# A change to a kernel

A Trainium2 kernel in Tile for eight cores. Each change is traced through the code before it is run; then its result is given, and at the end why.

## The inputs

From the reference program:

~~~python
D_MODEL = 1024
BATCH = 1
SEQ = 512
DEPTH = 1
N_META = 16
D_MIX = 2 * D_MODEL
EPS = 1e-6
HG_WIDTH = D_MIX // 2
HG_DK = 128
HG_HEADS = HG_WIDTH // 128
HG_DV = HG_WIDTH // HG_HEADS
HG_KEY = HG_HEADS * HG_DK
HG_CHUNK = 16
M2_WIDTH = D_MIX - HG_WIDTH
M2_HEADDIM = 64
M2_HEADS = M2_WIDTH // M2_HEADDIM
M2_STATE = 128
M2_GROUPS = 2
M2_HPG = M2_HEADS // M2_GROUPS
M2_GN = M2_GROUPS * M2_STATE
M2_XBC = M2_WIDTH + 2 * M2_GN
M2_CONV = 4
M2_CHUNK = 64
DT_MIN = 1e-3
DT_MAX = 1e-1
D_FF = 2816
FFN_CONV = 3
PROJ_SIZES = (HG_KEY, HG_KEY, HG_WIDTH, HG_WIDTH, M2_WIDTH, M2_XBC, M2_HEADS)
D_PROJ = sum(PROJ_SIZES)
PROJ_SPLITS = tuple(int(v) for v in np.cumsum(PROJ_SIZES)[:-1])
kernel_name = 'hybrid_hgrn2_mamba2_convffn'
_drawn_inputs = setup_float32
def setup_float32(seed: int = 0) -> dict:
    key = jax.random.key(0)
    ks = jax.random.split(key, 20)
    f32 = jnp.float32
    def nrm(k, shape, scale):
        return scale * jax.random.normal(k, shape, f32)
    def gain(k, shape):
        return 1.0 + 0.05 * jax.random.normal(k, shape, f32)
    dt0 = jnp.exp(jax.random.uniform(ks[8], (DEPTH, M2_HEADS), f32,
                                     minval=math.log(DT_MIN), maxval=math.log(DT_MAX)))
    dt_bias = dt0 + jnp.log(-jnp.expm1(-dt0))
    a_log = jnp.log(jax.random.uniform(ks[9], (DEPTH, M2_HEADS), f32, minval=1.0, maxval=16.0))
    return {
        'x': nrm(ks[0], (BATCH, SEQ, D_MODEL), 1.0),
        'meta_tokens': nrm(ks[1], (N_META, D_MODEL), 1.0),
        'norm1_w': gain(ks[2], (DEPTH, D_MODEL)),
        'w_in': nrm(ks[3], (DEPTH, D_MODEL, D_PROJ), D_MODEL ** -0.5),
        'hg_lb_logits': nrm(ks[4], (DEPTH + 1, HG_KEY), 0.1),
        'hg_norm_w': gain(ks[5], (DEPTH, HG_WIDTH)),
        'm2_conv_w': nrm(ks[6], (DEPTH, M2_CONV, M2_XBC), M2_CONV ** -0.5),
        'm2_conv_b': nrm(ks[7], (DEPTH, M2_XBC), 0.02),
        'm2_dt_bias': dt_bias,
        'm2_a_log': a_log,
        'm2_d': gain(ks[10], (DEPTH, M2_HEADS)),
        'm2_norm_w': gain(ks[11], (DEPTH, M2_WIDTH)),
        'w_out': nrm(ks[12], (DEPTH, D_MIX, D_MODEL), D_MIX ** -0.5),
        'norm2_w': gain(ks[13], (DEPTH, D_MODEL)),
        'ffn_w_up': nrm(ks[14], (DEPTH, D_MODEL, 2 * D_FF), D_MODEL ** -0.5),
        'ffn_conv_w': nrm(ks[15], (DEPTH, FFN_CONV, 2 * D_FF), FFN_CONV ** -0.5),
        'ffn_conv_b': nrm(ks[16], (DEPTH, 2 * D_FF), 0.02),
        'ffn_w_down': nrm(ks[17], (DEPTH, D_FF, D_MODEL), D_FF ** -0.5),
        'final_norm_w': gain(ks[18], (D_MODEL,)),
    }
def setup_float32(seed=0):
    import zlib
    import numpy as np
    out = dict(_drawn_inputs(seed))
    spreads = {}
    factors = {'hg_lb_logits': 8.0,
     'hg_norm_w': 3.04,
     'm2_conv_b': 3.345,
     'm2_d': 2.7,
     'ffn_conv_b': 4.606}
    for name, (base, spread) in spreads.items():
        noise = np.random.default_rng([zlib.crc32(name.encode()), seed]).standard_normal(out[name].shape)
        drawn = base * np.exp(spread * noise) if base else spread * noise
        out[name] = jnp.asarray(drawn.astype(out[name].dtype))
    for name, factor in factors.items():
        out[name] = (out[name] * factor).astype(out[name].dtype)
    return out
def setup_inputs():
    return {k: jnp.asarray(v).astype(jnp.bfloat16) for k, v in setup_float32(0).items()}
~~~

## The kernel

This version passes the check below.

~~~python
from concourse import bass, mybir
BF = mybir.dt.bfloat16
F32 = mybir.dt.float32
ACT = mybir.ActivationFunctionType
ALU = mybir.AluOpType
EPS = 1e-6
LN64 = 44.3614195558365
ALL = ("core_a", "core_b", "hbm")
def input_shard_spec():
    return {
        "hg_lb_logits": (None, ALL),
        "hg_norm_w": (None, ALL),
        "m2_dt_bias": (None, ALL),
        "m2_a_log": (None, ALL),
        "m2_d": (None, ALL),
        "w_out": (None, None, ALL),
        "norm2_w": (None, ALL),
        "ffn_w_down": (None, None, ALL),
        "final_norm_w": (ALL,),
    }
def kernel(tc, ins, outs):
    nc = tc.nc
    out = outs[0]
    V, S, G, PE, SP = nc.vector, nc.scalar, nc.gpsimd, nc.tensor, nc.sync
    S.preload_act_table_set("natural_log_exp_and_others")
    pid = SP.partition_id()
    grp = SP.snap(pid // 4)
    NB = 4
    WARM0, WARMA, WARMW, WARM2 = 14, 3, 0, 8
    ONES2 = 1.0019378662109375
    with tc.sbuf_pool(name="sb", bufs=1) as pool, tc.sbuf_pool(name="tm", bufs=2) as tpool, \
            tc.psum_pool(name="ps", bufs=4) as pp:
        def sb(shape, dt, name):
            return pool.tile(shape, dt, name=name)
        ONE = ("junk", "a1", "rg", "rgb", "r2", "r2b", "fs", "D", "E", "xn", "darep", "hn_", "ms_", "Eo",
               "yj", "hsq", "osq", "ort", "og", "cs")
        def tmp(shape, dt, name):
            base, _, blk = name.rpartition("_")
            meta = blk == "m"
            return tpool.tile(shape, dt, name=name, tag=base + ("m" if meta else ""),
                              bufs=1 if (meta or base in ONE) else 4 if base == "lh" else 2)
        def ps(free, dt=F32, tag="b"):
            t = pp.tile([128, 512] if dt == F32 else [128, 1024], dt, name="bank" + tag, tag=tag)
            return t
        xcat = pool.tile([128, NB, 1024], BF, name="xcat", tag="big")
        xm = sb([16, 1024], BF, "xm")
        wcat = sb([128, 8, 1026], BF, "wcat")
        w_in = ins["w_in"][0]
        R = sb([64, 128], BF, "R")
        R0 = sb([16, 128], BF, "R0")
        V.memset(R0[:], 0.0)
        R2 = sb([32, 128], BF, "R2")
        V.memset(R[:], 0.0)
        V.memset(R2[:], 0.0)
        def wload(dst, n, col):
            SP.dma_start(out=wcat[:, :, dst:dst + n],
                         in_=w_in[:, bass.ds(col, n)].rearrange("(j p) c -> p j c", p=128))
        S.dma_start(out=R0[0:8, :], in_=ins["norm1_w"][0].rearrange("(j c) -> j c", c=128))
        S.dma_start(out=R0[8:10, :], in_=ins["hg_lb_logits"][:, :])
        for b in range(NB):
            SP.dma_start(out=xcat[:, b, :], in_=ins["x"][0, b * 128:(b + 1) * 128, :])
            if b == 0:
                SP.dma_start(out=xm[:], in_=ins["meta_tokens"][:, :])
        dtb = sb([128, 2], BF, "dtb")
        alog = sb([128, 2], BF, "alog")
        dcol = sb([128, 1], BF, "dcol")
        wload(0, 128, 1024 + pid * 128)
        wload(1024, 2, 6656 + pid * 2)
        wload(896, 128, 2048 + pid * 128)
        for c, cc0 in enumerate((pid * 128, 1024 + grp * 128, 1280 + grp * 128)):
            SP.dma_start(out=R[12 + 4 * c:16 + 4 * c, :], in_=ins["m2_conv_w"][0, :, bass.ds(cc0, 128)])
            SP.dma_start(out=R[24 + c:25 + c, :], in_=ins["m2_conv_b"][:, bass.ds(cc0, 128)])
        wload(128, 128, pid * 128)
        wload(512, 128, 5120 + pid * 128)
        wload(640, 128, 6144 + grp * 128)
        wload(768, 128, 6400 + grp * 128)
        wload(384, 128, 4096 + pid * 128)
        wload(256, 128, 3072 + pid * 128)
        xs = sb([128, NB, 128], BF, "xs")
        xms = sb([16, 128], BF, "xms")
        SP.dma_start(out=xs[:], in_=ins["x"][0, :, bass.ds(pid * 128, 128)].rearrange("(b p) c -> p b c", p=128))
        SP.dma_start(out=xms[:], in_=ins["meta_tokens"][:, bass.ds(pid * 128, 128)])
        wo = sb([128, 16, 128], BF, "wo")
        SP.dma_start(out=wo[:], in_=ins["w_out"][0].rearrange("(j p) c -> p j c", p=128))
        for hf in range(2):
            fbase = hf * 2816 + pid * 352
            for i in range(3):
                for k in range(3):
                    r0 = hf * 9 + k * 3 + i
                    SP.dma_start(out=R2[r0:r0 + 1, 0:118], in_=ins["ffn_conv_w"][0, k:k + 1, bass.ds(fbase + 117 * i, 118)])
        wu = sb([128, 8, 704], BF, "wu")
        for hf in range(2):
            SP.dma_start(out=wu[:, :, hf * 352:hf * 352 + 352],
                         in_=ins["ffn_w_up"][0, :, bass.ds(hf * 2816 + pid * 352, 352)].rearrange("(j p) c -> p j c", p=128))
        wd = sb([128, 8, 3, 128], BF, "wd")
        wdr = ins["ffn_w_down"][0].rearrange("(r q) c -> q r c", q=352)
        for i in range(3):
            SP.dma_start(out=wd[0:118, :, i, :], in_=wdr[117 * i:117 * i + 118, :, :])
        fw = sb([128, 128], BF, "fw")
        SP.dma_start(out=fw[:], in_=ins["final_norm_w"][:].partition_broadcast(128))
        ident = sb([128, 128], BF, "ident")
        onesf = sb([128, 128], F32, "onesf")
        T1 = sb([128, 128], F32, "T1")
        Tst = sb([128, 128], F32, "Tst")
        mask = sb([128, 128], BF, "mask")
        o128 = sb([128, 128], BF, "o128")
        onec = sb([128, 1], BF, "onec")
        oner = sb([1, 128], BF, "oner")
        gsel = sb([8, 2, 128], BF, "gsel")
        c1024 = sb([8, 128], BF, "c1024")
        epsc = sb([128, 1], F32, "epsc")
        nl64 = sb([128, 1], F32, "nl64")
        p64 = sb([128, 1], F32, "p64")
        G.memset(onesf[:], 1.0)
        G.memset(ident[:], 0.0)
        G.affine_select(out=ident[:], in_=ident[:], compare_op=ALU.not_equal, fill=1.0, base=0,
                        pattern=[[-1, 128]], channel_multiplier=1)
        G.affine_select(out=T1[:], in_=onesf[:], compare_op=ALU.is_ge, fill=0.0, base=0,
                        pattern=[[1, 128]], channel_multiplier=-1)
        G.affine_select(out=Tst[:], in_=onesf[:], compare_op=ALU.is_gt, fill=0.0, base=0,
                        pattern=[[-1, 128]], channel_multiplier=1)
        G.tensor_copy(mask[:], T1[:])
        Tsb = sb([128, 128], BF, "Tsb")
        G.tensor_copy(Tsb[:], Tst[:])
        G.memset(o128[:], 1.0 / 128)
        G.memset(onec[:], 1.0)
        G.memset(oner[:], 1.0)
        G.memset(c1024[:], 1.0 / 1024)
        G.memset(epsc[:], EPS)
        G.memset(nl64[:], -LN64)
        G.memset(p64[:], 2.0 ** -64)
        G.memset(gsel[:], 1.0 / 512)
        G.affine_select(out=gsel[:, 0, :], in_=gsel[:, 0, :], compare_op=ALU.is_gt, fill=0.0, base=4,
                        pattern=[[0, 128]], channel_multiplier=-1)
        G.affine_select(out=gsel[:, 1, :], in_=gsel[:, 1, :], compare_op=ALU.is_ge, fill=0.0, base=-4,
                        pattern=[[0, 128]], channel_multiplier=1)
        warm = sb([128, 512], BF, "warm")
        V.memset(warm[:], 0.0)
        wps = ps(0)
        for i in range(WARM0):
            PE.matmul(wps[:], lhsT=warm[:, 0:128], rhs=warm[:], start=True, stop=True)
        RT0 = sb([128, 16], F32, "RT0")
        rp0 = ps(0, BF)
        PE.transpose(rp0[:, 0:16], R0[:], ident[0:16, 0:16])
        V.tensor_copy(RT0[:], rp0[:, 0:16])
        dcf = sb([128, 1], F32, "dcf")
        RT = sb([128, 64], F32, "RT")
        hgnw, n2w = RT[:, 10:11], RT[:, 11:12]
        lbt = sb([128, 8], F32, "lbt")
        lb, oml, noml = lbt[:, 5:6], lbt[:, 6:7], lbt[:, 7:8]
        nega = sb([128, 2], F32, "nega")
        def setup_small():
            rp = ps(64, BF)
            PE.transpose(rp[:, 0:64], R[:], ident[0:64, 0:64])
            V.tensor_copy(RT[:], rp[:, 0:64])
            V.tensor_tensor(lbt[:, 0:1], RT0[:, 8:9], RT0[:, 9:10], ALU.max)
            V.tensor_scalar(lbt[:, 1:3], RT0[:, 8:10], lbt[:, 0:1], None, ALU.subtract)
            S.activation(lbt[:, 1:3], lbt[:, 1:3], ACT.Exp)
            V.tensor_tensor(lbt[:, 3:4], lbt[:, 1:2], lbt[:, 2:3], ALU.add)
            V.reciprocal(lbt[:, 4:5], lbt[:, 3:4])
            V.tensor_scalar(lbt[:, 5:7], lbt[:, 1:3], lbt[:, 4:5], None, ALU.mult)
            V.tensor_scalar(lbt[:, 7:8], lbt[:, 6:7], -1.0, None, ALU.mult)
            S.activation(nega[:], alog[:], ACT.Exp)
            V.tensor_scalar(nega[:], nega[:], -1.0, None, ALU.mult)
            V.tensor_copy(dcf[:], dcol[:])
            G.tensor_tensor(cdiag[:], ident[:].unsqueeze(1).to_broadcast([128, 12, 128]),
                            RT[:, 12:24].unsqueeze(2).to_broadcast([128, 12, 128]), ALU.mult)
            V.tensor_scalar(ddiag[:], ident[:], dcf[:, 0:1], None, ALU.mult)
        cdiag = sb([128, 12, 128], BF, "cdiag")
        ddiag = sb([128, 128], BF, "ddiag")
        xr = sb([128, 3, 3 + 528], BF, "xr")
        G.memset(xr[:, :, 0:3], 0.0)
        TW = [130, 128, 128, 128]
        mixt = [sb([128, 2, TW[b]], BF, f"mixt{b}") for b in range(NB)]
        mrow = [sb([1, TW[b]], BF, f"mrow{b}") for b in range(NB)]
        mixall = [sb([128, 8, 2, TW[b]], BF, f"mixall{b}") for b in range(NB)]
        mrows = [sb([8, TW[b]], BF, f"mrows{b}") for b in range(NB)]
        hpay = [sb([128, TW[b]], BF, f"hpay{b}") for b in range(NB)]
        hown = [sb([128, TW[b]], BF, f"hown{b}") for b in range(NB)]
        hrow = [sb([1, TW[b]], BF, f"hrow{b}") for b in range(NB)]
        hall = [sb([128, 8, TW[b]], BF, f"hall{b}") for b in range(NB)]
        hrows = [sb([8, TW[b]], BF, f"hrows{b}") for b in range(NB)]
        actp = [sb([118, 3, 128], BF, f"actp{b}") for b in range(NB)]
        actall = [sb([118, 8, 3, 128], BF, f"actall{b}") for b in range(NB)]
        yp = [sb([128, 65], F32, f"yp{b}") for b in range(NB)]
        yall = [sb([128, 8, 65], F32, f"yall{b}") for b in range(NB)]
        def sigmoid(psv, shape, name):
            s = tmp(shape, F32, name)
            o = tmp(shape, BF, "o" + name)
            S.activation(s[:], psv, ACT.Exp, scale=-1.0)
            S.activation(s[:], s[:], ACT.Ln, bias=p64[0:shape[0], 0:1], scale=2.0 ** -64)
            S.activation(o[:], s[:], ACT.Exp, bias=nl64[0:shape[0], 0:1], scale=-1.0)
            return o
        def rsqrt(dst, src, tmp, scale=1.0):
            n = tmp.shape[0]
            S.activation(tmp, src, ACT.Ln, bias=epsc[0:n, 0:1], scale=scale)
            S.activation(dst, tmp, ACT.Exp, scale=-0.5)
        G.dma_start(out=dtb[:], in_=ins["m2_dt_bias"][0].partition_broadcast(128))
        G.dma_start(out=alog[:], in_=ins["m2_a_log"][0].partition_broadcast(128))
        G.dma_start(out=R[10:11, :], in_=ins["hg_norm_w"][:, :])
        G.dma_start(out=R[11:12, :], in_=ins["norm2_w"][:, :])
        G.dma_start(out=R[27:35, :], in_=ins["m2_norm_w"][0].rearrange("(j c) -> j c", c=128))
        G.dma_start(out=dcol[0:64, :], in_=ins["m2_d"][0, 0:1].partition_broadcast(64))
        G.dma_start(out=dcol[64:128, :], in_=ins["m2_d"][0, 1:2].partition_broadcast(64))
        BLK = [("m", 0, 16)] + [(str(b), 16 + 128 * b, 128) for b in range(NB)]
        def phase1():
            junk = [tpool.tile([128, 1024], BF, name=f"junk{i}", tag=("hn", "ms")[i], bufs=2) for i in range(2)]
            ssq = sb([128, 5], F32, "ssq")
            rs = sb([128, 5], F32, "rs")
            V.memset(ssq[:], 1.0)
            dg = sb([128, 5, 128], BF, "dg")
            rt = sb([128, 5], F32, "rt")
            def sq(b, eng):
                if eng is S:
                    S.activation(junk[0][:], xcat[:, b, :], ACT.Square, accum_out=ssq[:, b:b + 1])
                else:
                    V.scalar_tensor_tensor(junk[1][:], xcat[:, b, :], 1.0, xcat[:, b, :], ALU.mult, ALU.mult,
                                           accum_out=ssq[:, b:b + 1])
            def rst(b, e):
                S.activation(rt[:, b:e], ssq[:, b:e], ACT.Ln, bias=epsc[:, 0:1], scale=1.0 / 1024)
                S.activation(rs[:, b:e], rt[:, b:e], ACT.Exp, scale=-0.5)
                for q in range(b, e):
                    V.tensor_scalar(dg[:, q, :], ident[:], rs[:, q:q + 1], None, ALU.mult)
            uT = pool.tile([128, 8, 528], BF, name="uT", tag="uT")
            tbs = [ps(0, tag="pb"[j % 2]) for j in range(8)]
            def tr(b):
                for j in range(8):
                    PE.matmul(tbs[j][:, b * 128:(b + 1) * 128], lhsT=xcat[:, b, j * 128:(j + 1) * 128], rhs=dg[:, b, :],
                              start=True, stop=True)
            V.scalar_tensor_tensor(junk[1][0:16, :], xm[:], 1.0, xm[:], ALU.mult, ALU.mult, accum_out=ssq[0:16, 4:5])
            sq(0, S)
            rst(0, 1)
            sq(1, V)
            tr(0)
            sq(2, S)
            sq(3, V)
            rst(1, 3)
            tr(1)
            tr(2)
            rst(3, 5)
            tr(3)
            for j in range(8):
                if j % 2 == 0:
                    S.activation(uT[:, j, 16:528], tbs[j][:], ACT.Copy, scale=RT0[:, j:j + 1])
                else:
                    V.tensor_scalar(uT[:, j, 16:528], tbs[j][:], RT0[:, j:j + 1], None, ALU.mult)
            mt = ps(0)
            for j in range(8):
                PE.matmul(mt[:, j * 16:j * 16 + 16], lhsT=xm[:, j * 128:(j + 1) * 128], rhs=dg[0:16, 4, 0:16], start=True, stop=True)
            V.tensor_tensor(uT[:, :, 0:16], mt[:, 0:128].rearrange("p (j t) -> p j t", j=8),
                            RT0[:, 0:8].unsqueeze(2).to_broadcast([128, 8, 16]), ALU.mult)
            setup_small()
            gm = ps(0)
            def proj(c0, mi):
                t = ps(0, tag="p")
                for j in range(8):
                    PE.matmul(t[:], lhsT=wcat[:, j, c0:c0 + 128], rhs=uT[:, j, 16:528], start=(j == 0), stop=(j == 7))
                for j in range(8):
                    PE.matmul(gm[:, mi * 16:mi * 16 + 16], lhsT=wcat[:, j, c0:c0 + 128], rhs=uT[:, j, 0:16],
                              start=(j == 0), stop=(j == 7))
                return t[:], gm[:, mi * 16:mi * 16 + 16]
            fx, fm = proj(0, 0)
            fsg = pool.tile([128, 528], F32, name="fsg", tag="fsg")
            S.activation(fsg[:, 16:528], fx, ACT.Exp, scale=-1.0)
            S.activation(fsg[:, 0:16], fm, ACT.Exp, scale=-1.0)
            S.activation(fsg[:], fsg[:], ACT.Ln, bias=p64[:, 0:1], scale=2.0 ** -64)
            S.activation(fsg[:], fsg[:], ACT.Exp, bias=nl64[:, 0:1], scale=-1.0)
            lf = pool.tile([128, 533], F32, name="lf", tag="lf")
            d0 = pool.tile([128, 533], F32, name="d0", tag="d0")
            G.memset(lf[:, 0:1], 0.0)
            G.memset(d0[:], 1.0)
            G.memset(d0[:, 0:1], 0.0)
            lfx = lf[:, 17:533].rearrange("p (b c) -> p b c", c=129)
            G.memset(lfx[:, :, 0:1], 0.0)
            G.memset(d0[:, 17:533].rearrange("p (b c) -> p b c", c=129)[:, :, 0:1], 0.0)
            fs4 = fsg[:, 16:528].rearrange("p (b t) -> p b t", b=4)
            S.activation(lfx[:, :, 1:129], fs4, ACT.Ln, bias=lb, scale=oml)
            S.activation(lf[:, 1:17], fsg[:, 0:16], ACT.Ln, bias=lb, scale=oml)
            vn = sb([128, 5, 128], BF, "vn")
            dtt = sb([128, 5, 2], F32, "dtt")
            G.memset(dtt[:], 0.0)
            bkA, bkB = ps(0), ps(0)
            place = [(bkA, 260), (bkA, 0), (bkA, 130), (bkB, 0), (bkB, 130)]
            for i, (nm, t0, T) in enumerate(BLK):
                bk, o = place[i]
                for j in range(8):
                    PE.matmul(bk[0:T, o:o + 130], lhsT=uT[:, j, t0:t0 + T], rhs=wcat[:, j, 896:1026], start=(j == 0), stop=(j == 7))
            for bk, s0 in ((bkA, 1), (bkB, 3)):
                w = bk[:, 0:260].rearrange("p (b c) -> p b c", c=130)
                V.tensor_copy(vn[:, s0:s0 + 2, :], w[:, :, 0:128])
                V.tensor_tensor(dtt[:, s0:s0 + 2, :], w[:, :, 128:130], dtb[:].unsqueeze(1).to_broadcast([128, 2, 2]), ALU.add)
            V.tensor_copy(vn[0:16, 0, :], bkA[0:16, 260:388])
            V.tensor_tensor(dtt[0:16, 0, :], bkA[0:16, 388:390], dtb[0:16, :], ALU.add)
            ab = sb([128, 5, 2], F32, "ab")
            S.activation(ab[:], dtt[:], ACT.Abs)
            S.activation(ab[:], ab[:], ACT.Exp, scale=-1.0)
            S.activation(ab[:], ab[:], ACT.Ln, bias=onesf[:, 0:1])
            dt2 = sb([128, 5, 2], F32, "dt2")
            V.scalar_tensor_tensor(dt2[:], dtt[:], 0.0, ab[:], ALU.max, ALU.add)
            lndt = sb([128, 5, 2], F32, "lndt")
            S.activation(lndt[:], dt2[:], ACT.Ln, bias=p64[:, 0:1])
            da = sb([128, 5, 2], F32, "da")
            G.memset(da[:], 0.0)
            V.tensor_tensor(da[:, 1:5, :], dt2[:, 1:5, :], nega[:].unsqueeze(1).to_broadcast([128, 4, 2]), ALU.mult)
            V.tensor_tensor(da[0:16, 0, :], dt2[0:16, 0, :], nega[0:16, :], ALU.mult)
            daf = da[:].rearrange("p b h -> p (b h)")
            cm = gm[:, 112:160]
            def xproj(c):
                px, pm = proj(512 + 128 * c, 2 + c)
                V.tensor_copy(xr[:, c, 19:531], px)
                V.tensor_copy(xr[:, c, 3:19], pm)
            xproj(1)
            xproj(2)
            xproj(0)
            bt = sb([128, 533], F32, "bt")
            V.tensor_tensor_scan(bt[:], d0[:], lf[:], 0.0, ALU.mult, ALU.add)
            kk = sb([128, 528], BF, "kk")
            V.tensor_scalar(kk[:], fsg[:], noml, oml, ALU.mult, ALU.add)
            btx = bt[:, 17:533].rearrange("p (b c) -> p b c", c=129)
            v = btx[:, :, 1:129]
            b0v = btx[:, :, 0:128]
            vm = bt[:, 1:17]
            Dall = pool.tile([128, 2048], F32, name="Dall", tag="big")
            D16 = Dall[:, 0:512]
            Dh = Dall[:, 512:1792].rearrange("p (l n) -> p l n", l=5)
            V.tensor_tensor(D16.rearrange("p (b n s) -> p b n s", b=4, s=16), v.rearrange("p b (n s) -> p b n s", s=16),
                            b0v.rearrange("p b (n s) -> p b n s", s=16)[:, :, :, 0:1].to_broadcast([128, 4, 8, 16]), ALU.subtract)
            E16 = sb([128, 528], BF, "E16")
            En = sb([128, 528], BF, "En")
            Esq = sb([128, 512], BF, "Esq")
            Esk = sb([128, 528], BF, "Esk")
            Eh = sb([128, 5, 256], BF, "Eh")
            S.activation(Esk[:, 0:16], vm, ACT.Exp, bias=bt[:, 16:17], scale=-1.0)
            for b in range(4):
                S.activation(Esk[:, 16 + 128 * b:144 + 128 * b], v[:, b, :], ACT.Exp, bias=btx[:, b, 128:129], scale=-1.0)
            dend = sb([128, 4], F32, "dend")
            S.activation(dend[:], btx[:, :, 128], ACT.Exp)
            S.activation(E16[:, 0:16], vm, ACT.Exp)
            S.activation(E16[:, 16:528], D16, ACT.Exp)
            S.activation(En[:, 0:16], vm, ACT.Exp, scale=-1.0)
            S.activation(En[:, 16:528], D16, ACT.Exp, scale=-1.0)
            S.activation(Esq[:].rearrange("p (b t) -> p b t", b=4), v, ACT.Exp)
            kst = Esk
            V.tensor_tensor(kst[:], kk[:], Esk[:], ALU.mult)
            ki = En
            V.tensor_tensor(ki[:], kk[:], En[:], ALU.mult)
            def lvl(ap, s):
                return ap.rearrange("p b (n h s) -> p b n h s", h=2, s=s)
            for l, (s, hh, qside) in enumerate(((16, 0, 0), (32, 0, 0), (32, 1, 1), (64, 1, 1), (64, 0, 0))):
                n = 64 // s
                o = Dh[:, l, :].rearrange("p (b n s) -> p b n s", b=4, s=s)
                vv = v.rearrange("p b (n h s) -> p b n h s", h=2, s=s)[:, :, :, hh, :]
                mm = b0v.rearrange("p b (n s) -> p b n s", s=2 * s)[:, :, :, s:s + 1].to_broadcast([128, 4, n, s])
                E_ = G if l in (0, 4) else V
                if qside:
                    E_.tensor_tensor(o, vv, mm, ALU.subtract)
                else:
                    E_.tensor_tensor(o, mm, vv, ALU.subtract)
            S.activation(Eh[:], Dh, ACT.Exp)
            L = Eh[:].rearrange("p l (b n) -> p l b n", b=4)
            def half(t, s, hh):
                return t[:, 16:528].rearrange("p (n h s) -> p n h s", h=2, s=s)[:, :, hh, :]
            def lmul(l, src, s, hh):
                V.tensor_tensor(Eh[:, l, :].rearrange("p (n s) -> p n s", s=s), half(src, s, hh),
                                Eh[:, l, :].rearrange("p (n s) -> p n s", s=s), ALU.mult)
            for l, s in ((0, 16), (1, 32), (4, 64)):
                lmul(l, kk, s, 0)
            gsm = ps(0)
            PE.matmul(gsm[:, 0:10], lhsT=Tst[:], rhs=daf, start=True, stop=True)
            PE.matmul(gsm[:, 10:20], lhsT=onesf[:], rhs=daf, start=True, stop=True)
            dex = sb([128, 20], F32, "dex")
            S.activation(dex[:], gsm[:, 0:20], ACT.Exp)
            wdt = sb([128, 10], F32, "wdt")
            V.tensor_tensor(wdt[:], dex[:, 0:10], dt2[:].rearrange("p b h -> p (b h)"), ALU.mult)
            dhl = sb([128, 2, 10], BF, "dhl")
            V.tensor_copy(dhl[:, 0, :], daf)
            V.tensor_tensor(dhl[:, 1, :], daf, dhl[:, 0, :], ALU.subtract)
            darep = sb([128, 2, 10, 64], BF, "darep")
            G.tensor_copy(darep[:], dhl[:].unsqueeze(3).to_broadcast([128, 2, 10, 64]))
            Es = sb([128, 5, 2, 128], BF, "Es")
            Eo = sb([128, 4, 128], BF, "Eo")
            for i, (nm, t0, T) in enumerate(BLK):
                lh = tmp([128, 2, 2, 128], BF, f"lh_{nm}")
                (G if i in (0, 3) else V).tensor_tensor(
                    lh[0:T, :, :, 0:T], Tsb[0:T, 0:T].unsqueeze(1).unsqueeze(1).to_broadcast([T, 2, 2, T]),
                    dhl[0:T, :, 2 * i:2 * i + 2].unsqueeze(3).to_broadcast([T, 2, 2, T]), ALU.mult)
                gp = ps(0)
                for h in range(2):
                    for z in range(2):
                        PE.matmul(gp[0:T, h * 128:h * 128 + T], lhsT=lh[0:T, z, h, 0:T], rhs=mask[0:T, 0:T], start=(z == 0), stop=(z == 1))
                if i:
                    for z in range(2):
                        PE.matmul(gp[:, 256:384], lhsT=darep[:, z, 2 * i:2 * i + 2, :].rearrange("p h c -> p (h c)"), rhs=mask[:],
                                  start=(z == 0), stop=(z == 1))
                for h in range(2):
                    S.activation(Es[0:T, i, h, 0:T], gp[0:T, h * 128:h * 128 + T], ACT.Exp, bias=lndt[0:T, i, h:h + 1])
                G.affine_select(out=Es[0:T, i, :, 0:T], in_=Es[0:T, i, :, 0:T], compare_op=ALU.is_ge, fill=0.0, base=0,
                                pattern=[[0, 2], [1, T]], channel_multiplier=-1)
                if i:
                    S.activation(Eo[:, i - 1, :], gp[:, 256:384], ACT.Exp)
            ken = sb([128, 5, 128], BF, "ken")
            ktp = ps(0, BF)
            for i, (nm, t0, T) in enumerate(BLK):
                PE.transpose(ktp[0:T, i * 128:(i + 1) * 128], kst[:, t0:t0 + T], ident[:])
            V.tensor_copy(ken[:, 1:5, :], ktp[:, 128:640].rearrange("p (b c) -> p b c", b=4))
            V.tensor_copy(ken[0:16, 0, :], ktp[0:16, 0:128])
            xbc = sb([128, 3, 528], BF, "xbc")
            def conv(c):
                cp = ps(0, tag="p")
                for k in range(4):
                    PE.matmul(cp[:], lhsT=cdiag[:, c * 4 + k, :], rhs=xr[:, c, 16 + k:528 + k], start=(k == 0), stop=(k == 3))
                for k in range(4):
                    PE.matmul(cm[:, c * 16:c * 16 + 16], lhsT=cdiag[:, c * 4 + k, :], rhs=xr[:, c, k:16 + k], start=(k == 0), stop=(k == 3))
                return cp
            def csilu(c, cp):
                S.activation(xbc[:, c, 16:528], cp[:], ACT.Silu, bias=RT[:, 24 + c:25 + c])
                S.activation(xbc[:, c, 0:16], cm[:, c * 16:c * 16 + 16], ACT.Silu, bias=RT[:, 24 + c:25 + c])
            cp1 = conv(1)
            cp2 = conv(2)
            cp0 = conv(0)
            qx, qm = proj(128, 1)
            upS = ps(0)
            for i in range(4):
                nm, t0, T = BLK[i]
                PE.matmul(upS[:, i * 128:(i + 1) * 128], lhsT=ken[0:T, i, :], rhs=vn[0:T, i, :], start=True, stop=True)
            St = sb([128, 4, 128], BF, "St")
            V.tensor_copy(St[:, 0, :], upS[:, 0:128])
            for i in range(1, 4):
                V.scalar_tensor_tensor(St[:, i, :], St[:, i - 1, :], dend[:, i - 1:i], upS[:, i * 128:(i + 1) * 128], ALU.mult, ALU.add)
            csilu(1, cp1)
            csilu(2, cp2)
            csilu(0, cp0)
            qs = sb([128, 528], BF, "qs")
            S.activation(qs[:, 16:528], qx, ACT.Silu)
            S.activation(qs[:, 0:16], qm, ACT.Silu)
            q16 = E16
            V.tensor_tensor(q16[:], qs[:], E16[:], ALU.mult)
            qst = Esq
            V.tensor_tensor(qst[:], qs[:, 16:528], Esq[:], ALU.mult)
            lmul(2, qs, 32, 1)
            lmul(3, qs, 64, 1)
            zx, zm = proj(384, 5)
            xT, BT, CT = (xbc[:, c, :] for c in range(3))
            cbx = ps(0, tag="p")
            for b in range(NB):
                t0 = 16 + 128 * b
                PE.matmul(cbx[:, b * 128:(b + 1) * 128], lhsT=BT[:, t0:t0 + 128], rhs=CT[:, t0:t0 + 128], start=True, stop=True)
            cbm = gm[:, 176:192]
            PE.matmul(cbm[0:16, 0:16], lhsT=BT[:, 0:16], rhs=CT[:, 0:16], start=True, stop=True)
            V.tensor_tensor(Es[0:16, 0, :, 0:16], cbm[0:16, 0:16].unsqueeze(1).to_broadcast([16, 2, 16]), Es[0:16, 0, :, 0:16], ALU.mult)
            for b in range(NB):
                V.tensor_tensor(Es[:, b + 1, :, :], cbx[:, b * 128:(b + 1) * 128].unsqueeze(1).to_broadcast([128, 2, 128]),
                                Es[:, b + 1, :, :], ALU.mult)
            xB = pool.tile([128, 5, 256], BF, name="xB", tag="lf")
            ntp = ps(0, BF)
            ntm = ktp[:, 640:896]
            for i, (nm, t0, T) in enumerate(BLK):
                tgt = ntm[:, 0:256] if i == 0 else ntp[:, (i - 1) * 256:i * 256]
                PE.transpose(tgt[0:T, 128:256], BT[:, t0:t0 + T], ident[:])
            for i, (nm, t0, T) in enumerate(BLK):
                tgt = ntm[:, 0:256] if i == 0 else ntp[:, (i - 1) * 256:i * 256]
                PE.transpose(tgt[0:T, 0:128], xT[:, t0:t0 + T], ident[:])
            zs = sb([128, 528], BF, "zs")
            gs = sb([128, 528], BF, "gs")
            gx, gmm = proj(256, 6)
            S.activation(zs[:, 16:528], zx, ACT.Silu)
            S.copy(xB[0:16, 0, :], ntm[0:16, 0:256])
            S.copy(xB[:, 1:3, :], ntp[:, 0:512].rearrange("p (b c) -> p b c", b=2))
            S.copy(xB[:, 3:5, :], ntp[:, 512:1024].rearrange("p (b c) -> p b c", b=2))
            S.activation(gs[:, 16:528], gx, ACT.Silu)
            S.activation(zs[:, 0:16], zm, ACT.Silu)
            S.activation(gs[:, 0:16], gmm, ACT.Silu)
            S.preload_act_table_set("natural_log_exp_and_others")
            xw = pool.tile([128, 5, 2, 64], BF, name="xw", tag="fsg")
            V.tensor_tensor(xw[0:16, 0, :, :], xB[0:16, 0, 0:128].rearrange("p (h c) -> p h c", h=2),
                            wdt[0:16, 0:2].unsqueeze(2).to_broadcast([16, 2, 64]), ALU.mult)
            for i0, n in ((1, 2), (3, 1)):
                V.tensor_tensor(xw[:, i0:i0 + n, :, :], xB[:, i0:i0 + n, 0:128].rearrange("p b (h c) -> p b h c", h=2),
                                wdt[:, 2 * i0:2 * i0 + 2 * n].rearrange("p (b h) -> p b h", h=2).unsqueeze(3).to_broadcast([128, n, 2, 64]), ALU.mult)
            upM = ps(0, tag="p")
            Mt = sb([128, 4, 128], BF, "Mt")
            def mstates(part):
                if part == 0:
                    for i in range(4):
                        nm, t0, T = BLK[i]
                        PE.matmul(upM[:, i * 128:(i + 1) * 128], lhsT=xB[0:T, i, 128:256],
                                  rhs=xw[0:T, i, :, :].rearrange("p h c -> p (h c)"), start=True, stop=True)
                    V.tensor_copy(Mt[:, 0, :], upM[:, 0:128])
                for i in ((1,), (2, 3))[part]:
                    for h in range(2):
                        V.scalar_tensor_tensor(Mt[:, i, h * 64:h * 64 + 64], Mt[:, i - 1, h * 64:h * 64 + 64],
                                               dex[:, 10 + 2 * i + h:11 + 2 * i + h], upM[:, i * 128 + h * 64:i * 128 + h * 64 + 64],
                                               ALU.mult, ALU.add)
            spx = ps(0, tag="p")
            sp0 = ps(0)
            mb = ps(0)
            sm = pool.tile([128, 4, 128], BF, name="sm", tag="d0")
            smm = sb([16, 16], BF, "smm")
            def scores(b):
                spx_ = spx if b else sp0
                if b == 0:
                    PE.matmul(mb[0:16, 400:416], lhsT=ki[:, 0:16], rhs=q16[:, 0:16], start=True, stop=True)
                    V.tensor_tensor(smm[:], mb[0:16, 400:416], mask[0:16, 0:16], ALU.mult)
                t0, o = 16 + 128 * b, 128 * b
                PE.matmul(spx_[:, o:o + 128], lhsT=ki[:, t0:t0 + 128], rhs=q16[:, t0:t0 + 128], start=True, stop=True)
                for p in range(4):
                    a = 32 * p
                    PE.matmul(spx_[a:a + 16, o + a + 16:o + a + 32], lhsT=L[:, 0, b, p * 16:p * 16 + 16],
                              rhs=q16[:, t0 + a + 16:t0 + a + 32], start=True, stop=True, tile_position=(0, a))
                for p in range(2):
                    a = 64 * p
                    PE.matmul(spx_[a:a + 32, o + a + 32:o + a + 64], lhsT=L[:, 1, b, p * 32:p * 32 + 32],
                              rhs=L[:, 2, b, p * 32:p * 32 + 32], start=True, stop=True, tile_position=(0, a))
                PE.matmul(spx_[0:64, o + 64:o + 128], lhsT=L[:, 4, b, :], rhs=L[:, 3, b, :], start=True, stop=True,
                          tile_position=(0, 0))
            G.tensor_tensor(wo[:, 8:16, :], wo[:, 8:16, :], RT[:, 27:35].unsqueeze(2).to_broadcast([128, 8, 128]), ALU.mult)
            def smask(part):
                if part == 0:
                    V.tensor_tensor(sm[:, 0, :], sp0[:, 0:128], mask[:], ALU.mult)
                else:
                    V.tensor_tensor(sm[:, 1, :], spx[:, 128:256], mask[:], ALU.mult)
                    V.tensor_tensor(sm[:, 2:4, :], spx[:, 256:512].rearrange("p (b t) -> p b t", b=2),
                                    mask[:].unsqueeze(1).to_broadcast([128, 2, 128]), ALU.mult)
            return dict(scores=scores, smask=smask, mstates=mstates, gm=mb, vn=vn, sm=sm, smm=smm, St=St, Mt=Mt, qst=qst, xbc=xbc, zs=zs, gs=gs, xB=xB, Es=Es, Eo=Eo)
        state = {}
        ast = {}
        def dummies(t, n):
            for _ in range(n):
                PE.matmul(t[:, 0:256], lhsT=warm[:, 0:128], rhs=warm[:, 0:256], start=True, stop=True)
        class Chunk:
            def __init__(self, c):
                self.i = i = 0 if c == "m" else int(c) + 1
                self.meta = meta = i == 0
                self.b = b = max(i - 1, 0)
                self.nm, self.t0, self.T = BLK[i]
                T = self.T
                self.oc = slice(14, 16) if meta else slice(self.t0, self.t0 + T)
                self.mc = slice(14, 16) if meta else slice(0, T)
                self.No = 2 if meta else T
                self.qo = 8 if meta else 256
                self.dst = slice(0, 2) if meta else slice(TW[b] - 128, TW[b])
            def N(self, s):
                return f"{s}_{self.nm}"
            def P(self):
                i, b, T, No = self.i, self.b, self.T, self.No
                sm = ph["smm"][:, self.mc] if self.meta else ph["sm"][:, b, :]
                self.op = op = ph["gm"][:, 0:128] if self.meta else ps(0)
                if not self.meta:
                    dummies(op, (0, 6, 3, 3)[b])
                PE.matmul(op[:, 0:No], lhsT=ph["vn"][0:T, i, :], rhs=sm, start=True, stop=self.meta)
                if not self.meta:
                    PE.matmul(op[:, 0:No], lhsT=ph["St"][:, b, :], rhs=ph["qst"][:, 128 * b:128 * b + 128], start=False, stop=True)
                if self.meta:
                    self.Y()
                self.osq = tmp([128, No], BF, self.N("osq"))
                S.activation(self.osq[:], op[:, 0:No], ACT.Square)
            def Y(self):
                i, b, T, No, mc = self.i, self.b, self.T, self.No, self.mc
                xT, CT = ph["xbc"][:, 0, :], ph["xbc"][:, 2, :]
                if not self.meta:
                    yop = ps(0, tag="p")[:, 0:128]
                    PE.matmul(yop, lhsT=ph["Mt"][:, b, :], rhs=CT[:, self.oc], start=True, stop=True)
                    self.y1 = tmp([128, No], BF, self.N("y1"))
                    V.tensor_tensor(self.y1[:], yop, ph["Eo"][:, b, :], ALU.mult)
                self.yps = yps = self.op[:, 16:] if self.meta else ps(0, tag="p")
                PE.matmul(yps[:, 0:No], lhsT=ddiag[:], rhs=xT[:, self.oc], start=True, stop=False)
                for h in range(2):
                    PE.matmul(yps[h * 64:h * 64 + 64, 0:No], lhsT=ph["xB"][0:T, i, h * 64:h * 64 + 64], rhs=ph["Es"][0:T, i, h, mc],
                              start=False, stop=self.meta, tile_position=(0, h * 64))
            def Q(self):
                No, op = self.No, self.op
                PE.matmul(op[:, self.qo:self.qo + No], lhsT=o128[:], rhs=self.osq[:], start=True, stop=True)
                ort = tmp([128, No], F32, self.N("ort"))
                self.orb = tmp([128, No], BF, self.N("orb"))
                rsqrt(self.orb[:], op[:, self.qo:self.qo + No], ort[:])
            def Z(self):
                No, yps = self.No, self.yps
                if not self.meta:
                    PE.matmul(yps[:, 0:No], lhsT=ident[:], rhs=self.y1[:], start=False, stop=True)
                yo = mixt[self.b][:, 1, self.dst]
                V.tensor_tensor(yo, yps[:, 0:No], ph["zs"][:, self.oc], ALU.mult)
                self.ysq = tmp([128, No], BF, self.N("ysq"))
                S.activation(self.ysq[:], yo, ACT.Square)
            def R(self):
                og = tmp([128, self.No], BF, self.N("og"))
                V.tensor_tensor(og[:], ph["gs"][:, self.oc], self.orb[:], ALU.mult)
                V.scalar_tensor_tensor(mixt[self.b][:, 0, self.dst], self.op[:, 0:self.No], hgnw, og[:], ALU.mult, ALU.mult)
            def T_(self):
                No = self.No
                PE.matmul(    self.yps[0:1, self.qo // 2:self.qo // 2 + No], lhsT=onec[:], rhs=self.ysq[:], start=True, stop=True)
                S.copy(mrow[self.b][:, self.dst],     self.yps[0:1, self.qo // 2:self.qo // 2 + No])
        def late_setup():
            RT2 = sb([128, 32], F32, "RT2")
            fdiag = pool.tile([128, 18, 128], BF, name="fdiag", tag="uT")
            rawt = pool.tile([128, 6, 514], BF, name="rawt", tag="big")
            state["fdiag"], state["rawt"] = fdiag, rawt
            G.memset(rawt[96:128, :, :].rearrange("p a b -> p (a b)").bitcast(F32), ONES2)
            rp2 = ps(0, BF)
            PE.transpose(rp2[:, 0:32], R2[:], ident[0:32, 0:32])
            V.tensor_copy(RT2[:], rp2[:, 0:32])
            for q in range(6):
                G.tensor_tensor(fdiag[:, 3 * q:3 * q + 3, :], ident[:].unsqueeze(1).to_broadcast([128, 3, 128]),
                                RT2[:, 3 * q:3 * q + 3].unsqueeze(2).to_broadcast([128, 3, 128]), ALU.mult)
            for hf in range(2):
                for ii in range(3):
                    SP.dma_start(out=fdiag[118:119, hf * 9 + ii, 0:118],
                                 in_=ins["ffn_conv_b"][:, bass.ds(hf * 2816 + pid * 352 + 117 * ii, 118)])
        wst, ust, cst = {}, {}, {}
        def stage_W(b):
            T = TW[b]
            N = lambda s: f"{s}_{b}"
            gpp = ps(0)
            dummies(gpp, WARMW)
            for g in range(2):
                PE.matmul(gpp[:, g * T:(g + 1) * T], lhsT=gsel[:, g, :], rhs=mrows[b][:], start=True, stop=True)
            rg = tmp([128, 2, T], F32, N("rg"))
            S.activation(rg[:], gpp[:, 0:2 * T].rearrange("p (g t) -> p g t", g=2), ACT.Ln, bias=epsc[:, 0:1])
            rgb = tmp([128, 2, T], BF, N("rgb"))
            S.activation(rgb[:], rg[:], ACT.Exp, scale=-0.5)
            ms = tmp([128, 8, T], BF, N("ms"))
            wst[b] = ms
            for g in range(2):
                V.tensor_tensor(ms[:, 4 * g:4 * g + 4, :], mixall[b][:, 4 * g:4 * g + 4, 1, :],
                                rgb[:, g:g + 1, :].to_broadcast([128, 4, T]), ALU.mult)
        def stage_W2(b):
            T = TW[b]
            N = lambda s: f"{s}_{b}"
            ms = wst[b]
            hp = ps(0, tag="p")
            wst[b] = (ms, hp)
            if b == 0:
                PE.matmul(hp[:, 0:2], lhsT=xms[:], rhs=ident[0:16, 14:16], start=True, stop=False)
                PE.matmul(hp[:, 2:130], lhsT=xs[:, 0, :], rhs=ident[:], start=False, stop=False)
            else:
                PE.matmul(hp[:, 0:T], lhsT=xs[:, b, :], rhs=ident[:], start=True, stop=False)
            for r in range(8):
                PE.matmul(hp[:, 0:T], lhsT=wo[:, r, :], rhs=mixall[b][:, r, 0, :], start=False, stop=False)
        def stage_W2b(b):
            T = TW[b]
            N = lambda s: f"{s}_{b}"
            ms, hp = wst[b]
            for r in range(8):
                PE.matmul(hp[:, 0:T], lhsT=wo[:, 8 + r, :], rhs=ms[:, r, :], start=False, stop=(r == 7))
        def stage_W2c(b):
            T = TW[b]
            N = lambda s: f"{s}_{b}"
            ms, hp = wst[b]
            hsq = tmp([128, T], BF, N("hsq"))
            S.activation(hsq[:], hp[:, 0:T], ACT.Square)
            V.tensor_scalar(hpay[b][:], hp[:, 0:T], n2w, None, ALU.mult)
            V.tensor_copy(hown[b][:], hp[:, 0:T])
            cst[b] = hsq
        def stage_W3(b):
            T = TW[b]
            hsq = cst[b]
            rp2 = ps(0)
            PE.matmul(rp2[0:1, 0:T], lhsT=onec[:], rhs=hsq[:], start=True, stop=True)
            S.copy(hrow[b][:], rp2[0:1, 0:T])
        def stage_U(b):
            T = TW[b]
            N = lambda s: f"{s}_{b}"
            mp = ps(0)
            PE.matmul(mp[:, 0:T], lhsT=c1024[:], rhs=hrows[b][:], start=True, stop=True)
            r2 = tmp([128, T], F32, N("r2"))
            S.activation(r2[:], mp[:, 0:T], ACT.Ln, bias=epsc[:, 0:1])
            r2b = tmp([128, T], BF, N("r2b"))
            S.activation(r2b[:], r2[:], ACT.Exp, scale=-0.5)
            hn = tmp([128, 8, T], BF, N("hn"))
            V.tensor_tensor(hn[:], hall[b][:], r2b[:].unsqueeze(1).to_broadcast([128, 8, T]), ALU.mult)
            ust[b] = hn
        def stage_U2(b, halves):
            rawt = state["rawt"]
            T = TW[b]
            w0 = 0 if b == 0 else 130 + 128 * (b - 1)
            hn = ust[b]
            for hf in halves:
                upt = ps(0, tag="p")
                u3 = upt[0:118, 0:3 * T].rearrange("p (i t) -> p i t", i=3)
                for i in range(3):
                    c0 = hf * 352 + i * 117
                    for j in range(8):
                        PE.matmul(u3[:, i, :], lhsT=wu[:, j, c0:c0 + 118], rhs=hn[:, j, :], start=(j == 0), stop=(j == 7))
                if hf == 0:
                    S.copy(rawt[0:118, 0:3, w0:w0 + T], u3)
                else:
                    V.tensor_copy(rawt[0:118, 3:6, w0:w0 + T], u3)
        def stage_U3(b):
            fdiag, rawt = state["fdiag"], state["rawt"]
            N = lambda s: f"{s}_{b}"
            cps = []
            for hf in range(2):
                cpt = ps(0, tag="p")
                c3 = cpt[0:118, 0:384].rearrange("p (i t) -> p i t", i=3)
                for i in range(3):
                    for k in range(3):
                        PE.matmul(c3[:, i, :], lhsT=fdiag[:, hf * 9 + k * 3 + i, 0:118],
                                  rhs=rawt[:, hf * 3 + i, b * 128 + k:b * 128 + k + 128], start=(k == 0), stop=(k == 2))
                cps.append(c3)
            a1 = tmp([118, 3, 128], BF, N("a1"))
            gv = tmp([118, 3, 128], BF, N("gv"))
            s = sigmoid(cps[0], [118, 3, 128], N("fs"))
            sb16 = s
            V.tensor_copy(gv[:], cps[0])
            V.tensor_tensor(a1[:], gv[:], cps[1], ALU.mult)
            cst[("c", b)] = (a1, sb16)
        def stage_U4(b):
            a1, s = cst[("c", b)]
            V.tensor_tensor(actp[b][:], a1[:], s[:], ALU.mult)
        def stage_D(b):
            o0 = 2 if b == 0 else 0
            dp = ps(0)
            PE.matmul(dp[:, 0:128], lhsT=hown[b][:, o0:o0 + 128], rhs=ident[:], start=True, stop=False)
            for r in range(8):
                for i in range(3):
                    K = 118 if i == 2 else 117
                    PE.matmul(dp[:, 0:128], lhsT=actall[b][0:K, r, i, :], rhs=wd[0:K, r, i, :], start=False,
                              stop=(r == 7 and i == 2))
            V.tensor_tensor(yp[b][:, 0:64].bitcast(BF), dp[:, 0:128], fw[:], ALU.mult)
            yj = tmp([128, 128], BF, f"yj_{b}")
            S.activation(yj[:], dp[:, 0:128], ACT.Square, accum_out=yp[b][:, 64:65])
        def stage_F(b):
            tot = tmp([128, 2], F32, f"tot_{b}")
            V.reduce_sum(tot[:, 0:1], yall[b][:, :, 64],
                         axis=mybir.AxisListType.X)
            rsqrt(tot[:, 1:2], tot[:, 0:1], tot[:, 0:1], scale=1.0 / 1024)
            ob = tpool.tile([128, 8, 128], BF, name=f"ob_{b}", tag="ob" if b < 2 else "hn", bufs=2)
            yv = yall[b][:, :, 0:64].bitcast(BF)
            S.activation(ob[:, 0:3, :], yv[:, 0:3, :], ACT.Copy, scale=tot[:, 1:2])
            V.tensor_scalar(ob[:, 3:8, :], yv[:, 3:8, :], tot[:, 1:2], None, ALU.mult)
            SP.dma_start(out=out[0, b * 128:(b + 1) * 128, :], in_=ob[:].rearrange("p r c -> p (r c)"))
        shared = [t[:] for lst in (mixall, mrows, hall, hrows, actall, yall) for t in lst]
        with tc.manual_schedule(engines={mybir.EngineType.Activation}):
            ph = phase1()
        with tc.collective(replica_groups=[list(range(8))], shared_outs=shared, sems=4 * NB) as cc:
            def gather(sem, pairs):
                tot = 0
                for o, i, pat in pairs:
                    tot += cc.remote_dma_broadcast_einops(o[:], i[:], remote_sem=sem, repeat=pat)
                cc.wait_inc(sem, tot, acquire=[o[:] for o, _, _ in pairs])
            def Gx(b):
                gather(cc.sems[b], [(mrows[b], mrow[b], "R p f -> S (R p) f"),
                                    (mixall[b], mixt[b], "R p a f -> S p R a f")])
            def W(b):
                stage_W3(b)
                gather(cc.sems[NB + b], [(hrows[b], hrow[b], "R p f -> S (R p) f"),
                                         (hall[b], hpay[b], "R p f -> S p R f")])
            def U(b):
                stage_U4(b)
                gather(cc.sems[2 * NB + b], [(actall[b], actp[b], "R p i f -> S p R i f")])
            def Dn(b):
                stage_D(b)
                gather(cc.sems[3 * NB + b], [(yall[b], yp[b], "R p f -> S p R f")])
            seq = ("S0 K0 M0 Pm P0 Y0 S1 Qm Q0 Zm Z0 S2 S3 K1 P1 Tm T0 Rm R0 G0 M1 Y1 Q1 Z1 P2 Y2 T1 R1 G1 Q2 Z2 P3 Y3 T2 R2 G2 Q3 Z3 T3 R3 G3 L0 "
                   "Wp0 Wm0 Wp1 Wn0 Wq0 Wm1 Wr0 Wp2 Wn1 Wq1 Wm2 Wr1 Wp3 Wn2 Wq2 Wm3 Wr2 Up0 Wn3 Wq3 Wr3 Up1 Ug0 Uv0 Ug1 Up2 Cc0 Uv1 Ca0 Ug2 Up3 "
                   "Cc1 Uv2 Ca1 Ug3 Cc2 Uv3 Ca2 Cc3 D0 Ca3 D1 F0 D2 F1 X0 D3 F2 F3")
            def X(b):
                t = ps(0)
                n = 512
                for i in range(WARM2):
                    PE.matmul(t[:, 0:n], lhsT=warm[:, 0:128], rhs=warm[:, 0:n], start=True, stop=True)
            def chunk(c, f):
                if c not in ast:
                    ast[c] = Chunk(c)
                getattr(ast[c], f)()
            fns = dict(Wp=stage_W, Wm=stage_W2, Wn=stage_W2b, Wq=stage_W2c, Wr=W, Up=stage_U, Ug=lambda b: stage_U2(b, (0,)), Uv=lambda b: stage_U2(b, (1,)),
                       Cc=stage_U3, Ca=U, D=Dn, F=stage_F, X=X,
                       S=ph["scores"], K=ph["smask"], M=ph["mstates"], G=Gx, L=lambda b: late_setup())
            ET = mybir.EngineType
            with tc.manual_schedule(engines={ET.PE, ET.Activation, ET.DVE, ET.Pool}):
                for w in seq.split():
                    if w[:-1] in "PYQZRT":
                        chunk(w[-1], w[:-1].replace("T", "T_"))
                    else:
                        fns[w[:-1]](int(w[-1]))
~~~

## The check

Each version is built for the chip and then run in the instruction-level simulator with its race detector on. The run must end, and the outputs must be finite and agree with the reference within bounds. A version can fail by a data race, a semaphore race, a deadlock, NaN or inf, wrong values, a read of memory that it has not written, or a refusal by the build. The simulator fills memory that was never written with NaN and refuses most reads of bytes that still belong to an earlier tile. Tile gives a tile its slot at its first write; tiles of one tag take their slots in the order in which the code first writes them, while other ready work may be reordered; a deadlock over slots is found when the kernel is built.

## Change 1, to the kernel above

~~~diff
--- before.py
+++ after.py
@@ -128,6 +128,8 @@
         G.memset(c1024[:], 1.0 / 1024)
         G.memset(epsc[:], EPS)
         G.memset(nl64[:], -LN64)
+        mhalf = sb([128, 1], F32, 'mhalf')
+        G.memset(mhalf[:], -0.5)
         G.memset(p64[:], 2.0 ** -64)
         G.memset(gsel[:], 1.0 / 512)
         G.affine_select(out=gsel[:, 0, :], in_=gsel[:, 0, :], compare_op=ALU.is_gt, fill=0.0, base=4,
@@ -572,7 +574,7 @@
                 PE.matmul(op[:, self.qo:self.qo + No], lhsT=o128[:], rhs=self.osq[:], start=True, stop=True)
                 ort = tmp([128, No], F32, self.N("ort"))
                 self.orb = tmp([128, No], BF, self.N("orb"))
-                rsqrt(self.orb[:], op[:, self.qo:self.qo + No], ort[:])
+                G.tensor_tensor(self.orb[:], op[:, self.qo:self.qo + No], mhalf[:, 0:1].to_broadcast([128, No]), ALU.pow)
             def Z(self):
                 No, yps = self.No, self.yps
                 if not self.meta:
~~~

### Trace

1. The diff has two hunks.
   - Hunk 1, in the constants block: a new tile `mhalf = sb([128, 1], F32, 'mhalf')` in the `bufs=1` SBUF pool, filled by `G.memset(mhalf[:], -0.5)`.
   - Hunk 2, in `Chunk.Q`: the call `rsqrt(self.orb[:], op[...], ort[:])`, two Activation instructions (Ln with bias `epsc`, Exp with scale -0.5), becomes one `G.tensor_tensor(..., ALU.pow)`. It reads `op[:, self.qo:self.qo + No]` and a broadcast of `mhalf`, and writes `self.orb`. The tile `ort` stays declared. No semaphore, tag or loop is altered directly.

2. Hunk 1, the new tile. Its name `mhalf` appears nowhere else in the kernel, and `sb` passes it as the tile's own name, so it shares no slot with another tile. Its one writer is the full-tile memset, [128, 1] F32, on the Pool queue, placed long before `phase1()`. Growth is 4 bytes of data per partition before padding, which is small. The bytes are written before the first `Q`, and both accesses are on G. Tile tracks `mhalf`, so it orders the read after the memset. This hunk holds.

3. Hunk 2, which memory does `op` live in? In `P`: `self.op = op = ph["gm"][:, 0:128] if self.meta else ps(0)`.
   - `ps` returns `pp.tile([128, 512] ...)` from `tc.psum_pool(name="ps", bufs=4)`, so for chunks 0 to 3 `op` is a PSUM bank.
   - For the meta chunk `ph["gm"]` is `mb`, from `return dict(... gm=mb ...)`, and `mb = ps(0)`, again a PSUM bank.
   - The preceding line in `Q` is `PE.matmul(op[:, self.qo:self.qo + No], lhsT=o128[:], ...)`, and TensorE writes only to PSUM.

   All five trips agree.

4. Trips of `Q` with numbers. The first in `seq` is `Qm`: `qo=8`, `No=2`, so the Pool instruction reads columns 8:10 of `mb`. Next is `Q0`: `qo=256`, `No=128`, columns 256:384 of a fresh bank. The middle trip `Q1` and the last trip `Q3` have the same shape. Each reads [128, No] F32, in range of 512 columns, so no bound is crossed.

5. Is a Pool read of PSUM legal? `G` is bound by `V, S, G, PE, SP = nc.vector, nc.scalar, nc.gpsimd, nc.tensor, nc.sync`, so the engine is named explicitly and no automatic engine choice can move it to VectorE. The Trainium skill, on its PSUM page, says that GpSimd has no PSUM read or write port and that any such op with a PSUM operand fails the compiler back end's verifier. The first input, `op[:, self.qo:...]`, is exactly that. The failure follows from the operand's memory space, whatever the values or schedule.

6. Does existing code hold a Pool access to PSUM that would weaken this reading? The other G arithmetic reads `ident`, `RT`, `dhl`, `Tsb`, `wo`, `RT2` and `v`/`b0v`, which are views of the SBUF tile `bt`. `G.affine_select` works on `ident`, `onesf`, `T1`, `Tst`, `gsel` and `Es`, and `G.tensor_copy` on `T1`, `Tst` and `dhl`, all SBUF. The new line alone pairs G with a bank.

7. The second operand and the unused tile. `mhalf[:, 0:1].to_broadcast([128, No])` matches the [128, No] shape and is in SBUF. `ort` now has no writer and no reader; a slot is given at first write, so it takes none and nothing waits on it. Whether the builder takes `ALU.pow` in a GpSimd tensor_tensor, or objects to a tile never written, the Trainium skill does not say.

8. The values, were the instruction to run. The old form is exp(-0.5·ln(mean + EPS)); the new one is mean^(-0.5) without EPS. `osq` holds squares of the hg output and `o128` averages 128 of them. For means well above 1e-6 the results nearly agree; a zero mean would yield inf, where EPS had bounded it. The printed lines do not fix the smallest mean. This is only reached if the kernel builds.

9. Ordering around the removed pair. The dependency from the `o128` matmul to the reader and from the reader to `R`, which reads `self.orb`, is tracked from tile accesses, and Pool is already among the engines of the second `manual_schedule`. No hand-placed wait went with the removed pair, so no race takes precedence.

10. Weighing: the PSUM operand on the Pool engine is certain on all five trips and is met at build time, before any simulated instruction. The missing EPS is at most a later, value-dependent matter. The forecast is a refusal by the build at the `G.tensor_tensor` in `Q`.

Verdict before the run: the build refuses it (chance of passing: 3 in 100).

### Result

The version was refused by the build.

~~~text
ValueError: I-867 (InstTensorTensor): ins[0], tensor 'bankb_809', is in PSUM, which the Pool engine (nc.gpsimd) cannot read or write, and the compiler refuses it. Issue this instruction on nc.vector or nc.scalar, or give it a tensor in SBUF
~~~

## Trying a fix

Step 5 found this fault. `bankb_809` is a tile that `ps` makes with its default tag "b", and `ins[0]` of I-867 is the `op[:, self.qo:self.qo + No]` operand of the Pool instruction. VectorE must first bring the mean to SBUF; `ort` is free for it.

~~~diff
--- before.py
+++ after.py
@@ -575,5 +575,6 @@
                 ort = tmp([128, No], F32, self.N("ort"))
                 self.orb = tmp([128, No], BF, self.N("orb"))
-                G.tensor_tensor(self.orb[:], op[:, self.qo:self.qo + No], mhalf[:, 0:1].to_broadcast([128, No]), ALU.pow)
+                V.tensor_scalar(ort[:], op[:, self.qo:self.qo + No], EPS, None, ALU.add)
+                G.tensor_tensor(self.orb[:], ort[:], mhalf[:, 0:1].to_broadcast([128, No]), ALU.pow)
             def Z(self):
                 No, yps = self.No, self.yps
~~~

VectorE may read PSUM, and the Pool instruction then has only SBUF operands. Adding EPS restores the bound lost in step 8. Tag "ort" has one slot, so each VectorE write waits for the previous Pool read, which the code issues earlier, so no cycle arises. The main risk is a refusal of ALU.pow or of its broadcast operand on Pool, hidden by the first message. A pass is likely. Chance of passing: 85 in 100.

The patched version passed the check.

The run confirms that the build takes `ALU.pow` with its broadcast operand on Pool and that the outputs agree. The patched version was not run on a chip. The patch cures the fault and keeps the Pool power, but gives up the single instruction. No run tested whether the added `EPS` was needed. No other printed Pool line takes PSUM.

"VectorE must first bring the mean" is too strong: ScalarE may read PSUM too. "each VectorE write waits for the previous Pool read" is false for `Qm` and `Q0`: `Qm` uses tag "ortm", and `Q0` writes "ort" first. The waits are those of `Q1` to `Q3`.

## Why change 1 failed

GpSimd can neither read nor write PSUM; the rule comes from the Trainium skill's page on PSUM, and the message repeats it. Before the change, both instructions of `rsqrt` ran on ScalarE, which may read PSUM: the Ln read the bank and wrote `ort` in SBUF, and the Exp went from `ort` to `orb`.

On a chip. The build refuses this version, so no program exists and nothing reaches a chip.

The trace in hindsight. The forecast was right, and for the right cause. Step 5 decided it, resting on step 3's proof that `op` is a PSUM bank in every chunk.

The column ranges of step 4 recount correctly: 8:10 for `Qm`, and 256:384 for `Q0` to `Q3`.

The pass of the patched version settles one doubt of step 7: the build takes `ALU.pow` in a Pool `tensor_tensor`. It does not settle the other, an `ort` that is never written, since the patched version writes `ort`. Step 8's concern, the missing EPS, was not run either, since the patched version adds `EPS` before the power.

To carry over. When an instruction is moved to `nc.gpsimd`, trace each tensor operand back to the pool that allocated it, through aliases such as `self.op` and `ph["gm"]`; one operand in PSUM is enough for the build to refuse it.
